# A change to a kernel

A Trainium2 kernel in Tile for eight cores. Each change is traced through the code before it is run; then its result is given, and at the end why.

## The inputs

From the reference program:

~~~python
D_MODEL = 1024
BATCH = 1
SEQ = 1024
DEPTH = 1
HEAD_DIM = 64
D_MIX = D_MODEL
DIFF_HEADS = (3 * D_MIX) // (8 * HEAD_DIM)
DIFF_DV = HEAD_DIM
DIFF_DK = HEAD_DIM // 2
DSA_HEADS = (3 * D_MIX) // (8 * HEAD_DIM)
DSA_DH = HEAD_DIM
DSA_LATENT = 2 * HEAD_DIM
N_IDX_HEADS = 8
D_IDX = 64
DSA_TOPK_MAX = 256
RET_HEADS = D_MIX // HEAD_DIM - DIFF_HEADS - DSA_HEADS
RET_DK = HEAD_DIM
RET_DV = HEAD_DIM
RET_CHUNK = 128
Q_BLOCK = 128
ROPE_BASE = 10000.0
NORM_EPS = 1e-6
NEG = -1e30
IDX_SCALE = (N_IDX_HEADS ** -0.5) * (D_IDX ** -0.5)
IN_SIZES = (
    DIFF_HEADS * 2 * DIFF_DK,
    DIFF_HEADS * 2 * DIFF_DK,
    DIFF_HEADS * DIFF_DV,
    DSA_HEADS * DSA_DH,
    DSA_LATENT,
    N_IDX_HEADS * D_IDX,
    D_IDX,
    N_IDX_HEADS,
    RET_HEADS * RET_DK,
    RET_HEADS * RET_DK,
    RET_HEADS * RET_DV,
    D_MIX,
)
IN_COLS = sum(IN_SIZES)
kernel_name = "hymba_style_diff_dsa_retention_trunk"
_drawn_inputs = setup_float32
def setup_float32(seed: int = 0) -> dict:
    key = jax.random.key(0)
    ks = jax.random.split(key, 11)
    f32 = jnp.float32
    x = jax.random.normal(ks[0], (BATCH, SEQ, D_MODEL), f32)
    attn_norm = 1.0 + 0.02 * jax.random.normal(ks[1], (DEPTH, D_MODEL), f32)
    w_in = jax.random.normal(ks[2], (DEPTH, D_MODEL, IN_COLS), f32) * D_MODEL ** -0.5
    diff_lambda = 0.1 * jax.random.normal(ks[3], (DEPTH, 4, DIFF_DK), f32)
    diff_norm = 1.0 + 0.02 * jax.random.normal(ks[4], (DEPTH, DIFF_DV), f32)
    kv_norm = 1.0 + 0.02 * jax.random.normal(ks[5], (DEPTH, DSA_LATENT), f32)
    w_uk = jax.random.normal(ks[6], (DEPTH, DSA_HEADS, DSA_DH, DSA_LATENT), f32) * DSA_LATENT ** -0.5
    w_uv = jax.random.normal(ks[7], (DEPTH, DSA_HEADS, DSA_LATENT, DSA_DH), f32) * DSA_LATENT ** -0.5
    ret_norm = 1.0 + 0.02 * jax.random.normal(ks[8], (DEPTH, RET_DV), f32)
    w_out = jax.random.normal(ks[9], (DEPTH, D_MIX, D_MODEL), f32) * (D_MIX ** -0.5) * (2 * DEPTH) ** -0.5
    final_norm = 1.0 + 0.02 * jax.random.normal(ks[10], (D_MODEL,), f32)
    return {"x": x, "attn_norm": attn_norm, "w_in": w_in, "diff_lambda": diff_lambda,
            "diff_norm": diff_norm, "kv_norm": kv_norm, "w_uk": w_uk, "w_uv": w_uv,
            "ret_norm": ret_norm, "w_out": w_out, "final_norm": final_norm}
def setup_float32(seed=0):
    import zlib
    import numpy as np
    out = dict(_drawn_inputs(seed))
    spreads = {}
    factors = {'attn_norm': 4.254,
     'diff_lambda': 3.831,
     'diff_norm': 8.0,
     'kv_norm': 8.0,
     'ret_norm': 8.0,
     'final_norm': 2.922}
    for name, (base, spread) in spreads.items():
        noise = np.random.default_rng([zlib.crc32(name.encode()), seed]).standard_normal(out[name].shape)
        drawn = base * np.exp(spread * noise) if base else spread * noise
        out[name] = __import__('jax').numpy.asarray(drawn.astype(out[name].dtype))
    for name, factor in factors.items():
        out[name] = (out[name] * factor).astype(out[name].dtype)
    return out
def setup_inputs():
    return {k: jnp.asarray(v).astype(jnp.bfloat16) for k, v in setup_float32(0).items()}
~~~

## The kernel

This version passes the check below. Parts that the changes do not touch are left out, as marked.

~~~python
import math
import ml_dtypes
import numpy as np
import concourse.bass as bass
from concourse import mybir
BF = mybir.dt.bfloat16
F32 = mybir.dt.float32
FH = mybir.dt.float16
A = mybir.AluOpType
AF = mybir.ActivationFunctionType
AX = mybir.AxisListType
NB = 16
C_DQ, C_DK, C_DV, C_SQ, C_CKV, C_IQ, C_IK, C_IW = 0, 384, 768, 1152, 1536, 1664, 2176, 2240
C_RQ, C_RK, C_RV, C_G, C_END = 2248, 2504, 2760, 3016, 4040
EPS = 1e-6
NEG = -1e30
def input_shard_spec():
    return {}
def tables():
    S = 1024
# ... lines 21 to 30 left out
    for c in range(8):
        tok = key[c]
        ks = key.reshape(-1)
# ... lines 34 to 43 left out
def kernel(tc, ins, outs):
    nc = tc.nc
    V, S, P, T = nc.vector, nc.scalar, nc.gpsimd, nc.tensor
    ALL = [list(range(8))]
# ... lines 48 to 53 left out
    with contextlib.ExitStack() as es:
        sb = es.enter_context(tc.sbuf_pool(name="sb", bufs=1))
        wk = es.enter_context(tc.sbuf_pool(name="wk", bufs=2))
        ps = es.enter_context(tc.psum_pool(name="ps", bufs=2))
        ET = mybir.EngineType
        def t_(shape, dt=F32, name=None, tag=None):
            return sb.tile(shape, dt, name=name, tag=tag or name)
        def mm(shape=(128, 512), dt=F32, name="mm"):
            return ps.tile(list(shape), dt, name=name, tag="mm", bufs=2)
        def acc(shape=(128, 512), dt=F32, name="acc"):
            return ps.tile(list(shape), dt, name=name, tag="acc", bufs=2)
        def s2():
            return ps.tile([128, 2, 512], F32, name="s2", tag="s2", bufs=2)
        ld = nc.sync.dma_start
        xv = ins["x"][0].rearrange("(j r i) d -> r j i d", j=8, r=8, i=NB)
        wv = ins["w_in"][0].rearrange("(k p) c -> p k c", p=128)
# ... lines 70 to 72 left out
        def wload(w, c0, c1, k0, k1):
            ld(out=w[:, k0:k1, :], in_=wv[:, k0:k1, c0:c1])
        def after(w, dep):
            V.tensor_copy(w, dep)
        es.enter_context(tc.manual_schedule(engines={ET.PE, ET.Activation, ET.DVE, ET.Pool, ET.SP}))
        ik_all = t_([128, 8, 2, 128], BF, "ik_all")
        c1 = tc.collective(replica_groups=ALL, shared_outs=[ik_all[:]], sems=1)
        cc1 = c1.__enter__()
        wA = wtile("wA", C_CKV, C_RQ)
        wload(wA, C_CKV, C_RQ, 0, 2)
        idf = t_([128, 128], F32, "idf")
        ld(out=idf[:], in_=ident_d[:])
        gcol8 = t_([8, 128], BF, "gcol8")
        ld(out=gcol8[:], in_=ins["attn_norm"][0].rearrange("(k p) -> k p", p=128))
        pid = nc.sync.partition_id()
        x_sb = t_([128, 1024], BF, "x_sb")
        ld(out=x_sb[:], in_=xv[bass.ds(pid, 1)].rearrange("r j i d -> (r j) i d"))
        wload(wA, C_CKV, C_RQ, 2, 5)
        wload(wA, C_CKV, C_RQ, 5, 8)
        fc = t_([128, 1536], F32, "fc")
        ld(out=fc[:, 0:1024], in_=ftab_d[bass.ds(pid, 1), :, 0:1024].rearrange("r p c -> (r p) c"))
        wB = wtile("wB", C_DK, C_SQ)
        wload(wB, C_DK, C_SQ, 0, 4)
        wload(wB, C_DK, C_SQ, 4, 8)
        small = t_([128, 1024 + 64 + 128 + 64 + 128], BF, "small")
        def bload(off, ap, n):
            ld(out=small[:, off:off + n], in_=ap.partition_broadcast(128))
# ... lines 100 to 104 left out
        ld(out=iot[:], in_=iot_d[:])
        bc = t_([128, 128 + NB], BF, "bc")
        ld(out=bc[:], in_=btab_d[bass.ds(pid, 1)].rearrange("r p c -> (r p) c"))
        wC = wtile("wC", C_RQ, C_G)
        wD = wtile("wD", C_DQ, C_DK)
        wE = wtile("wE", C_SQ, C_CKV)
        wG = wtile("wG", C_G, C_END)
        wO = t_([128, 8, 1024], BF, "wO")
        wuk = t_([128, 3, 128], BF, "wuk")
        wuv = t_([128, 6, 64], BF, "wuv")
        onesb = t_([128, 128], BF, "onesb")
        V.memset(onesb[:], 1.0)
        warm = t_([128, 512], BF, "warm")
        V.memset(warm[:], 0.0)
        S.activation(warm[0:1, 0:1], onesb[0:1, 0:1], AF.Exp)
# ... lines 120 to 127 stand in the diff
        mW = t_([128, 256], FH, "mW")
        iks = t_([128, 4, 64], BF, "iks")
        rqB = t_([128, 2, 2, 128], BF, "rqB")
        qD = t_([128, 4, 3, 128], FH, "qD")
        nmd = t_([128, 4, 96], BF, "nmd")
        V.memset(mT[96:128, 0:4, :], 1.0)
        V.memset(mV[:, 0:390], 1.0)
        V.memset(iks[:, 3, :], 0.0)
        V.memset(qD[:], 0.0)
        V.memset(rqB[:], 0.0)
        V.memset(nmd[:], 0.0)
        onesf = t_([128, 128], F32, "onesf")
        P.memset(onesf[:], 1.0)
        mhalf = t_([128, 16], F32, "mhalf")
        P.memset(mhalf[:], -0.5)
        epsc = t_([128, 1], F32, "epsc")
        P.memset(epsc[:], EPS)
# ... lines 145 to 148 left out
        pTs = [t_([128, 12, 128], FH, f"pT{k}") for k in range(4)]
        P.memset(pTs[3][:, :, 0:NB * 7], 0.0)
        P.memset(pTs[2][:, :, 0:NB * 6], 0.0)
        idb = t_([128, 128], BF, "idb")
        V.tensor_copy(idb[:], idf[:])
        idh = t_([128, 128], FH, "idh")
        V.tensor_copy(idh[:], idf[:])
        def rstd(out, ssq, scale, n):
            P.tensor_scalar(out, ssq, scale, EPS, A.mult, A.add)
            P.tensor_tensor(out, out, mhalf[:, :n], A.pow)
# ... lines 159 to 165 left out
        for _ in range(9):
            T.matmul(wp[:], onesb[:], warm[:], start=True, stop=True)
        junk = t_([128, 1024], BF, "junk")
# ... lines 169 to 174 left out
        id6 = t_([128, 6, 128], BF, "id6")
        P.tensor_copy(id6[:], idb[:].unsqueeze(1).to_broadcast([128, 6, 128]))
        xg = t_([128, 8, 128], F32, "xg")
        xh = t_([128, 8, 128], BF, "xh")
        xl = t_([128, 8, 128], BF, "xl")
        uT = t_([128, 8, 128], FH, "uT")
# ... lines 181 to 204 left out
        V.tensor_copy(iks[:, 0:2, :], ikf[:].unsqueeze(1).to_broadcast([128, 2, 64]))
        V.tensor_tensor(iks[:, 2, :], ikf[:], iks[:, 0, :], A.subtract)
        V.tensor_tensor(uT[:], xg[:], rb[:, :128].unsqueeze(1).to_broadcast([128, 8, 128]), A.mult)
        ikt = acc((128, 2, 128), BF, "ikt")
        for a in range(2):
            T.transpose(ikt[:, a, :], iks[:, 2 * a:2 * a + 2, :].rearrange("p a b -> p (a b)"), idb[:])
        iproj(iq_p, C_IQ, C_IK, 1, range(2, 8))
        ik_mine = t_([128, 2, 128], BF, "ik_mine")
        S.copy(ik_mine[:], ikt[:])
        n1 = cc1.remote_dma_broadcast_einops(ik_all[:].rearrange("p r a t -> p r (a t)"), ik_mine[:].rearrange("p a t -> p (a t)"),
                                             remote_sem=cc1.sems[0], repeat="R p f -> S p R f")
        cc1.wait_inc(cc1.sems[0], n1, acquire=[ik_all[:]])
        c1.__exit__(None, None, None)
        aT = t_([128, 8, 4, 128], FH, "aT", "wA")
        aV = t_([128, 8, 518], FH, "aV")
        c2 = tc.collective(replica_groups=ALL, shared_outs=[aT[:], aV[:]], sems=2)
        P.memset(pTs[1][:, :, 0:NB * 5], 0.0)
        P.memset(pTs[0][:, :, 0:NB * 4], 0.0)
        aw = t_([128, 8], F32, "aw")
        V.tensor_single_scalar(aw[:], ikw[:], -1.0, A.mult)
# ... lines 225 to 238 stand in the diff
        iqT = t_([128, 8, 128], BF, "iqT")
        csq = t_([128, 1], F32, "csq")
        S.activation(junk[:, 0:128], ck_p[:, 0:128], AF.Square, accum_out=csq[:])
# ... lines 242 to 319 stand in the diff
            k, c = (kA, c) if c < 4 else (kR, c - 5)
            return k[0:p1, c, j].rearrange("p r i -> p (r i)")
        rng = t_([128, 1], F32, "rng")
        V.tensor_tensor(rng[:], mx[:], lo[:], A.subtract)
        stp = t_([128, NR], F32, "stp")
        V.tensor_scalar(stp[:], c3[:], rng[:], None, A.mult)
        nst = t_([128, NR], F32, "nst")
        V.tensor_single_scalar(nst[:], stp[:], -1.0, A.mult)
        cnt = t_([128, 1], F32, "cnt")
        an = t_([128, 1], F32, "an")
        n2 = t_([128, 1], F32, "n2")
        mm_ = t_([128, 1], F32, "mm_")
        base = t_([128, 2], F32, "base")
        t1 = t_([128, 1], F32, "t1")
        V.scalar_tensor_tensor(n2[:], stp[:, 0:1], -2.0, lo[:], A.mult, A.subtract)
        V.tensor_tensor(t1[:], lo[:], stp[:, 0:1], A.add)
        def probes(r):
            S.activation(jf[:], score[:], AF.Sign, bias=n2[:], accum_out=an[:])
            V.tensor_scalar(jb[:], score[:], t1[:], None, A.is_ge, A.add, accum_out=cnt[:])
            V.scalar_tensor_tensor(base[:, 0:1], stp[:, r:r + 1], -2.0 / 3 if r < NR - 1 else -1.25, t1[:], A.mult, A.add)
            V.scalar_tensor_tensor(base[:, 1:2], stp[:, r:r + 1], 1.0 / 3 if r < NR - 1 else 1.25, t1[:], A.mult, A.subtract)
        def narrow(r):
            V.tensor_single_scalar(an[:], an[:], -512.0, A.is_ge)
            V.scalar_tensor_tensor(mm_[:], cnt[:], 256.0, an[:], A.is_ge, A.add)
            V.scalar_tensor_tensor(n2[:], mm_[:], nst[:, r:r + 1], base[:, 1:2], A.mult, A.add)
            V.scalar_tensor_tensor(t1[:], mm_[:], stp[:, r:r + 1], base[:, 0:1], A.mult, A.add)
        acd = t_([128, 12, 128], BF, "acd")
        def diff_scores(j, pr, p1):
            n = 128 - NB * j
            sp = s2()
            for b in range(2):
                c = 2 * pr + b
                T.matmul(sp[:, b, 0:3 * n], kT(c, j, p1), qD[0:p1, c, :, NB * j:128], start=True, stop=False)
                T.matmul(sp[:, b, 0:3 * n].rearrange("p (a t) -> p a t", a=3)[:, :, 0:NB], bc[:, 0:128],
                         id6[:, 0:3, NB * j:NB * j + NB], start=False, stop=True)
            return sp[:, :, 0:3 * n].rearrange("p b (a t) -> p b a t", a=3)
        def diff_max(j, pr):
            sv = diff_scores(j, pr, 96)
            dst = acd[:, 6 * pr:6 * pr + 6, NB * j:128].rearrange("p (b a) t -> p b a t", b=2)
# ... lines 359 to 365 stand in the diff
            if do[pr] is None:
                do[pr] = acc()
            sv = diff_scores(j, pr, 128)
            S.activation(pT[:, 6 * pr:6 * pr + 6, NB * j:128].rearrange("p (b a) t -> p b a t", b=2), sv, AF.Exp)
        def diff_pv(j, pr):
            pT = pTs[j % 4]
            for m in range(6):
                h = 3 * pr + m // 2
                T.matmul(do[pr][:, m * 65:(m + 1) * 65], pT[:, 6 * pr + m, :], aV[:, j, h * 65:h * 65 + 65],
                         start=(j == 7 and m == 0), stop=(j == 0), skip_group_check=True)
        rT = t_([128, 8, 4, 128], BF, "rT", "wC")
        def ret_scores(j):
            n = 128 - NB * j
            if j:
                P.memset(rT[:, j, :, 0:NB * j], 0.0)
            rp = mm()
            for c in range(2):
                T.matmul(rp[:, c * 2 * n:(c + 1) * 2 * n], kT(5 + c, j), rqB[:, c, :, NB * j:128], start=True, stop=True)
            S.copy(rT[:, j, :, NB * j:128], rp[:, 0:4 * n].rearrange("p (h t) -> p h t", h=4))
            dgv = rT[:, j, :, NB * j:NB * j + NB]
            P.tensor_tensor(dgv, dgv, bc[:, 128:].unsqueeze(1).to_broadcast([128, 4, NB]), A.mult)
# ... lines 387 to 404 stand in the diff
            ss = wk.tile([128, 6], F32, name="ss")
            V.tensor_reduce(ss[:, 0:n], sq2[:, 0:n], AX.X, A.add)
            rstd(ss[:, 0:n], ss[:, 0:n], 1.0 / 64, n)
            P.tensor_tensor(sq2[:, 0:n], o, gate, A.mult)
            P.tensor_tensor(dst, sq2[:, 0:n], ss[:, 0:n].unsqueeze(2).to_broadcast([128, n, 64]), A.mult)
        nv = t_([128, 2, 64], F32, "nv")
        lv = small[:, 1280:1408].rearrange("p (a b d) -> p a b d", a=2, b=2)
        lp = t_([128, 2, 32], F32, "lp")
        ls = t_([128, 2], F32, "ls")
        nlam = t_([128, 1], F32, "nlam")
        P.tensor_single_scalar(nv[:, 0, :], small[:, 1024:1088], 0.5 * 0.8, A.mult)
        P.tensor_single_scalar(nv[:, 1, :], small[:, 1216:1280], 0.5, A.mult)
        P.tensor_tensor(lp[:], lv[:, :, 0], lv[:, :, 1], A.mult)
        rqk = t_([128, 8, 2, 32], F32, "rqk")
        cosT = fc[:, 1024:1280].rearrange("p (h d) -> p h d", h=8)
        sinT = fc[:, 1280:1536].rearrange("p (h d) -> p h d", h=8)
# ... lines 421 to 426 left out
        def rotate(q):
            P.tensor_tensor(ra[:, q], rqk[:, q, 0], cosT[:, q], A.mult)
            P.tensor_tensor(rb1[:, q], rqk[:, q, 1], sinT[:, q], A.mult)
            P.tensor_tensor(ro[:, q, 0], ra[:, q], rb1[:, q], A.subtract)
            P.tensor_tensor(ra2[:, q], rqk[:, q, 0], sinT[:, q], A.mult)
            P.tensor_tensor(rb2[:, q], rqk[:, q, 1], cosT[:, q], A.mult)
            P.tensor_tensor(ro[:, q, 1], ra2[:, q], rb2[:, q], A.add)
        def p_sq():
            sq_p = mm()
            for c in range(3):
                for k in range(8):
                    T.matmul(sq_p[:, c * 128:(c + 1) * 128], wE[:, k, c * 128:(c + 1) * 128], uT[:, k, :],
                             start=(k == 0), stop=(k == 7))
            S.copy(sqT[:], sq_p[:, 0:384].rearrange("p (c t) -> p c t", c=3))
        def p_ql():
            for g in range(2):
                ql_p = mm()
                for m in range(3):
                    h = 2 * m + g
                    p0 = (h % 2) * 64
# ... lines 447 to 492 stand in the diff
        S.copy(mR[:], rt[:])
        r4, r5 = cc3.sems
        n4 = cc3.remote_dma_broadcast_einops(aR[:].rearrange("p r a t -> p r (a t)"), mR[:].rearrange("p a t -> p (a t)"),
                                             remote_sem=r4, repeat="R p f -> S p R f")
        n5 = cc3.remote_dma_broadcast_einops(aW[:], mW[:], remote_sem=r5, repeat="R (j i) f -> S (R i) j f",
                                             sizes={"j": 8, "i": NB})
# ... lines 499 to 511 stand in the diff
                c = 2 * pr + b
# ... lines 513 to 547 stand in the diff
        for a in range(2):
# ... lines 549 to 558 stand in the diff
        V.tensor_scalar(e_[:], an[:], 0.5, 256.5, A.mult, A.add)
        few = t_([128, 1], F32, "few")
        V.tensor_scalar(few[:], e_[:], -0.25, -1e29, A.is_lt, A.mult)
        V.tensor_single_scalar(e_[:], e_[:], 0.5, A.max)
        pen = t_([128, 8], F32, "pen")
        V.tensor_scalar(pen[:], iot[:], e_[:], -10 * NEG, A.is_gt, A.mult)
        V.tensor_tensor(pen[:], z8[:], pen[:], A.add)
        nthr = t_([128, 1], F32, "nthr")
        V.tensor_reduce(nthr[:], pen[:], AX.X, A.min)
        thr = t_([128, 1], F32, "thr")
# ... lines 569 to 673 stand in the diff
                T.matmul(ro_p[:, h * 64:(h + 1) * 64], rT[:, j, h, :], aW[:, j, h * 64:(h + 1) * 64],
# ... lines 675 to 736 stand in the diff
        nn = []
        for g in range(2):
            nn.append(cc4.remote_dma_broadcast_einops(oa[:, :, g, :], om[:, g, :], remote_sem=cc4.sems[g],
                                                      repeat="R (j i) f -> S (R i) j f", sizes={"j": 8, "i": NB}))
        for g in range(2):
            cc4.wait_inc(cc4.sems[g], nn[g], acquire=[oa[:, :, g, :]])
        c4.__exit__(None, None, None)
        for g in range(2):
            ld(out=ov[:, :, g, :], in_=oa[:, :, g, :])
~~~

## The check

Each version is built for the chip and then run in the instruction-level simulator with its race detector on. The run must end, and the outputs must be finite and agree with the reference within bounds. A version can fail by a data race, a semaphore race, a deadlock, NaN or inf, wrong values, a read of memory that it has not written, or a refusal by the build. The simulator fills memory that was never written with NaN and refuses most reads of bytes that still belong to an earlier tile. Tile gives a tile its slot at its first write; tiles of one tag take their slots in the order in which the code first writes them, while other ready work may be reordered; a deadlock over slots is found when the kernel is built.

## Change 1, to the kernel above

~~~diff
--- before.py
+++ after.py
@@ -120,8 +120,8 @@
         wp = acc()
         for _ in range(11):
             T.matmul(wp[:], onesb[:], warm[:], start=True, stop=True)
-        twos = t_([128, 128], FH, "twos")
-        V.memset(twos[:], 2.0)
+        eighth = t_([128, 1], FH, "eighth")
+        V.memset(eighth[:], 0.125)
         mT = t_([128, 4, 128], FH, "mT")
         mV = t_([128, 518], FH, "mV")
         mR = t_([128, 2, 128], BF, "mR")
@@ -225,14 +225,18 @@
         V.tensor_tensor(aw[:], aw[:], ikw[:], A.max)
         sg = t_([128, 8], F32, "sg")
         S.activation(sg[:], ikw[:], AF.Sign)
+        cbp = t_([128, 1024], BF, "cbp")
+        S.mul(cbp[:], fc[:, 0:1024], -2.0)
         iqs = t_([128, 8, 2, 64], BF, "iqs")
         iqv = iq_p[:].rearrange("p (h d) -> p h d", h=8)
         S.copy(iqs[:, :, 0, :], iqv)
+        after(wD[0:1, 0, 0:1], iqs[0:1, 0, 0, 0:1])
         V.tensor_tensor(iqs[:, :, 1, :], iqv, iqs[:, :, 0, :], A.subtract)
         ck_p = mm()
         for k in range(8):
             T.matmul(ck_p[:, 0:128], uT[:, k, :], wA[:, k, 0:128], start=(k == 0), stop=(k == 7))
         cc2 = c2.__enter__()
+        wload(wD, C_DQ, C_DK, 0, 8)
         iqt = acc((128, 8, 128), BF, "iqt")
         for h in range(8):
             T.transpose(iqt[:, h, :], iqs[:, h].rearrange("p a d -> p (a d)"), idb[:])
@@ -242,78 +246,75 @@
         crs = t_([128, 1], F32, "crs")
         rstd(crs[:], csq[:], 1.0 / 128, 1)
         S.copy(iqT[:], iqt[:])
+        V.scalar_tensor_tensor(mV[:, 390:518], ck_p[:, 0:128], crs[:], small[:, 1088:1216], A.mult, A.mult)
         dk_p = mm()
         for c in range(4):
             for k in range(8):
                 T.matmul(dk_p[0:96, c * 128:(c + 1) * 128], wB[:, k, c * 96:(c + 1) * 96], uT[:, k, :],
                          start=(k == 0), stop=(k == 7))
         S.copy(mT[0:96, 0:4, :], dk_p[0:96, :].rearrange("p (c t) -> p c t", c=4))
-        score = t_([128, 1024], F32, "score")
-        def head(h):
-            sp = s2()
-            for g in range(2):
-                T.matmul(sp[:, g, :], iqT[:, h, :], ik_all[:, g * 4:g * 4 + 4, 0, :], start=True, stop=False)
-                T.matmul(sp[:, g, :], iqT[:, h, :], ik_all[:, g * 4:g * 4 + 4, 1, :], start=False, stop=True)
-            rl = wk.tile([128, 1024], F32, name="rl")
-            S.activation(rl[:], sp[:].rearrange("p a b -> p (a b)"), AF.Relu, scale=aw[:, h:h + 1])
-            if h == 7:
-                S.mul(rls[:], rl[:], sg[:, 7:8])
-            else:
-                V.scalar_tensor_tensor(score[:], rl[:], sg[:, h:h + 1], fc[:, 0:1024] if h == 0 else score[:], A.mult, A.add)
-        rls = t_([128, 1024], F32, "rls")
-        head(0)
-        head(7)
-        dv_p = mm()
-        for k in range(8):
-            T.matmul(dv_p[:, 0:384], uT[:, k, :], wB[:, k, 384:768], start=(k == 0), stop=(k == 7))
-        S.copy(mV[:, 0:390].rearrange("p (h e) -> p h e", h=6)[:, :, 0:64], dv_p[:, 0:384].rearrange("p (h e) -> p h e", h=6))
-        V.scalar_tensor_tensor(mV[:, 390:518], ck_p[:, 0:128], crs[:], small[:, 1088:1216], A.mult, A.mult)
+        after(wC[0:1, 0, 0:1], mT[0:1, 0, 0:1])
         r2, r3 = cc2.sems
-        n2 = cc2.remote_dma_broadcast_einops(aT[:].rearrange("p r a t -> p r (a t)"), mT[:].rearrange("p a t -> p (a t)"),
-                                             remote_sem=r2, repeat="R p f -> S p R f")
-        n3 = cc2.remote_dma_broadcast_einops(aV[:], mV[:], remote_sem=r3, repeat="R (j i) f -> S (R i) j f",
-                                             sizes={"j": 8, "i": NB})
-        cc2.wait_inc(r2, n2, acquire=[aT[:]])
-        cc2.wait_inc(r3, n3, acquire=[aV[:]])
-        c2.__exit__(None, None, None)
-        aR = t_([128, 8, 2, 128], BF, "aR", "xg")
-        aW = t_([128, 8, 256], FH, "aW")
-        co3 = tc.collective(replica_groups=ALL, shared_outs=[aR[:], aW[:]], sems=2)
-        cc3 = co3.__enter__()
-        after(wD[0:1, 0, 0:1], mV[0:1, 0:1])
-        wload(wD, C_DQ, C_DK, 0, 8)
+        n2_ = cc2.remote_dma_broadcast_einops(aT[:].rearrange("p r a t -> p r (a t)"), mT[:].rearrange("p a t -> p (a t)"),
+                                              remote_sem=r2, repeat="R p f -> S p R f")
         ld(out=fc[:, 1024:1536], in_=ftab_d[bass.ds(pid, 1), :, 1024:1536].rearrange("r p c -> (r p) c"))
         wload(wC, C_RQ, C_G, 0, 4)
         wload(wC, C_RQ, C_G, 4, 8)
         wload(wE, C_SQ, C_CKV, 0, 8)
         ld(out=wuk[:], in_=ins["w_uk"][0].rearrange("(c p) d r -> (p d) c r", p=2))
         ld(out=wuv[:], in_=ins["w_uv"][0].rearrange("h r d -> r h d"))
-        for g in range(2):
-            ld(out=wG[:, 4 * g:4 * g + 4, :], in_=wv[:, 4 * g:4 * g + 4, C_G:C_END])
+        score = t_([128, 1024], F32, "score")
+        rls = t_([128, 1024], F32, "rls")
+        sums = {0: score, 1: score, 2: score, 3: rls, 4: score, 5: rls, 6: score}
+        def head(h):
+            sp = s2()
+            for g in range(2):
+                T.matmul(sp[:, g, :], iqT[:, h, :], ik_all[:, g * 4:g * 4 + 4, 0, :], start=True, stop=False)
+                T.matmul(sp[:, g, :], iqT[:, h, :], ik_all[:, g * 4:g * 4 + 4, 1, :], start=False, stop=True)
+            rl = rls if h == 7 else wk.tile([128, 1024], F32, name="rl")
+            S.activation(rl[:], sp[:].rearrange("p a b -> p (a b)"), AF.Relu, scale=aw[:, h:h + 1])
+            if h == 7:
+                P.tensor_scalar(rls[:], rls[:], sg[:, 7:8], None, A.mult)
+            else:
+                o = sums[h]
+                V.scalar_tensor_tensor(o[:], rl[:], sg[:, h:h + 1], fc[:, 0:1024] if h == 0 else o[:], A.mult, A.add)
+        for h in (0, 1, 7, 2, 3, 4, 5, 6):
+            head(h)
         kA = t_([128, 4, 8, 8, NB], FH, "kA", "wB")
         kR = t_([128, 2, 8, 8, NB], BF, "kR")
         def reorder(dst, src):
             P.tensor_copy(dst, src.rearrange("p r (j i) -> p j r i", j=8))
+        cc2.wait_inc(r2, n2_, acquire=[aT[:]])
         for c in range(4):
             reorder(kA[:, c], aT[:, :, c, :])
-        for h in range(1, 6):
-            head(h)
         dq_p = acc()
         for c in range(4):
             for k in range(8):
                 T.matmul(dq_p[0:96, c * 128:(c + 1) * 128], wD[:, k, c * 96:(c + 1) * 96], uT[:, k, :],
                          start=(k == 0), stop=(k == 7))
-        head(6)
         for a in range(3):
             S.mul(qD[a * 32:a * 32 + 32, :, a, :], dq_p[a * 32:a * 32 + 32, :].rearrange("p (c t) -> p c t", c=4), 32 ** -0.5)
-        cbp = t_([128, 1024], BF, "cbp")
-        S.mul(cbp[:], fc[:, 0:1024], -2.0)
+        dv_p = mm()
+        for k in range(8):
+            T.matmul(dv_p[:, 0:384], uT[:, k, :], wB[:, k, 384:768], start=(k == 0), stop=(k == 7))
+        S.copy(mV[:, 0:390].rearrange("p (h e) -> p h e", h=6)[:, :, 0:64], dv_p[:, 0:384].rearrange("p (h e) -> p h e", h=6))
+        n3_ = cc2.remote_dma_broadcast_einops(aV[:], mV[:], remote_sem=r3, repeat="R (j i) f -> S (R i) j f",
+                                              sizes={"j": 8, "i": NB})
+        cc2.wait_inc(r3, n3_, acquire=[aV[:]])
+        c2.__exit__(None, None, None)
+        aR = t_([128, 8, 2, 128], BF, "aR", "xg")
+        aW = t_([128, 8, 256], FH, "aW")
+        co3 = tc.collective(replica_groups=ALL, shared_outs=[aR[:], aW[:]], sems=2)
+        cc3 = co3.__enter__()
         mx = t_([128, 1], F32, "mx")
         V.tensor_tensor_reduce(score[:], score[:], rls[:], 1.0, -1e37, A.add, A.max, mx[:])
         lo = t_([128, 1], F32, "lo")
         jf = junk
         jb = t_([128, 1024], BF, "jb", "xl")
         V.tensor_tensor_reduce(jf[:], score[:], cbp[:], 1.0, 1e30, A.add, A.min, lo[:])
+        after(wG[0:1, 0, 0:1], mV[0:1, 0:1])
+        for g in range(2):
+            ld(out=wG[:, 4 * g:4 * g + 4, :], in_=wv[:, 4 * g:4 * g + 4, C_G:C_END])
         def kT(c, j, p1=128):
             if c == 4:
                 return cT[:, j, :]
@@ -359,7 +360,9 @@
             if j == 0:
                 S.copy(dst, sv)
             else:
-                V.tensor_tensor(dst, sv, dst, A.max)
+                tv = wk.tile([128, 2, 3, 128 - NB * j], BF, name="rl")
+                S.copy(tv[:], sv)
+                V.tensor_tensor(dst, tv[:], dst, A.max)
         do = [None, None]
         def diff_exp(j, pr):
             pT = pTs[j % 4]
@@ -387,18 +390,16 @@
         sqT = t_([128, 3, 128], FH, "sqT")
         qlT = t_([128, 6, 128], FH, "qlT")
         cT = t_([128, 8, 128], FH, "cT", "iqs")
-        gts = t_([128, 640], F32, "gts")
-        gbT = t_([128, 3, 128], F32, "gbT")
-        y = t_([128, 640], FH, "y")
+        gts = t_([128, 1024], F32, "gts")
+        y = t_([128, 1024], FH, "y")
         yT = t_([128, 8, 128], FH, "yT", "iqT")
-        def gate_rows(g, c0, c1):
+        def gate_rows(g):
             gp = mm()
-            n = c1 - c0
             for k in range(8):
-                T.matmul(gp[:, 0:n], uT[:, k, :], wG[:, k, c0:c1], start=(k == 0), stop=(k == 7))
-            th_ = wk.tile([128, 384], F32, name="th_")
-            S.activation(th_[:, 0:n], gp[:, 0:n], AF.Tanh, scale=0.5)
-            V.scalar_tensor_tensor(gts[:, g * 384:g * 384 + n], th_[:, 0:n], 1.0, gp[:, 0:n], A.add, A.mult)
+                T.matmul(gp[:], uT[:, k, :], wG[:, k, g * 512:(g + 1) * 512], start=(k == 0), stop=(k == 7))
+            th_ = wk.tile([128, 512], F32, name="rl")
+            S.activation(th_[:], gp[:], AF.Tanh, scale=0.5)
+            V.scalar_tensor_tensor(gts[:, g * 512:(g + 1) * 512], th_[:], 1.0, gp[:], A.add, A.mult)
         def head_norm(o, n, gate, dst):
             sq2 = wk.tile([128, 6, 64], F32, name="sq2")
             P.tensor_tensor(sq2[:, 0:n], o, o, A.mult)
@@ -447,46 +448,45 @@
                     T.matmul(ql_p[:, m * 128:(m + 1) * 128], wuk[p0:p0 + 64, h // 2, :], sqT[p0:p0 + 64, h // 2, :],
                              start=True, stop=True)
                 S.mul(qlT[:, g:6:2, :], ql_p[:, 0:384].rearrange("p (h t) -> p h t", h=3), 64 ** -0.5)
-        diff_max(0, 0)
-        diff_max(0, 1)
-        V.tensor_reduce(ls[:], lp[:], AX.X, A.add)
-        probes(0)
-        diff_max(1, 0)
-        diff_max(1, 1)
-        diff_max(2, 0)
-        narrow(0)
-        probes(1)
-        diff_max(2, 1)
-        diff_max(3, 0)
-        diff_max(3, 1)
-        narrow(1)
-        probes(2)
+        units = [(j, pr) for j in range(8) for pr in range(2)]
+        pos = [0]
+        def maxes(n):
+            for j, pr in units[pos[0]:pos[0] + n]:
+                diff_max(j, pr)
+            pos[0] += n
+        eu = [(j, pr) for j in range(7, -1, -1) for pr in range(2)]
+        epos = [0, 0]
+        def exps(n):
+            for _ in range(n):
+                if epos[0] < 16:
+                    diff_exp(*eu[epos[0]])
+                    epos[0] += 1
+                while epos[1] < epos[0] - 2:
+                    diff_pv(*eu[epos[1]])
+                    epos[1] += 1
+        def pvs():
+            while epos[1] < epos[0]:
+                diff_pv(*eu[epos[1]])
+                epos[1] += 1
         rqk_p = mm()
         for k in range(8):
             T.matmul(rqk_p[:], uT[:, k, :], wC[:, k, 0:512], start=(k == 0), stop=(k == 7))
+        maxes(2)
         S.copy(rqk[:], rqk_p[:].rearrange("p (h a d) -> p h a d", h=8, a=2))
         rotate(slice(4, 8))
-        diff_max(4, 0)
-        diff_max(4, 1)
-        diff_max(5, 0)
-        narrow(2)
-        probes(3)
+        probes(0)
+        V.tensor_reduce(ls[:], lp[:], AX.X, A.add)
+        maxes(3)
         rv_p = mm()
         for k in range(8):
             T.matmul(rv_p[:, 0:256], uT[:, k, :], wC[:, k, 512:768], start=(k == 0), stop=(k == 7))
         S.copy(mW[:], rv_p[:, 0:256])
-        diff_max(5, 1)
-        diff_max(6, 0)
-        diff_max(6, 1)
-        diff_max(7, 0)
-        diff_max(7, 1)
-        narrow(3)
-        probes(4)
-        at = ps.tile([128, 12, 128], BF, name="at", tag="s2", bufs=2)
-        for m in range(12):
-            T.transpose(at[:, m, :], acd[:, m, :], idb[:])
-        V.tensor_reduce(nmd[:, :, 0:67:33], at[:].rearrange("p (c a) t -> p c a t", c=4), AX.X, A.max, negate=True)
-        narrow(4)
+        narrow(0)
+        probes(1)
+        maxes(4)
+        narrow(1)
+        probes(2)
+        maxes(4)
         rt = mm((128, 2, 128), BF, "rt")
         for c in range(2):
             T.transpose(rt[:, c, :], rof[:, 256 + c * 128:384 + c * 128], idb[:])
@@ -499,13 +499,24 @@
         cc3.wait_inc(r4, n4, acquire=[aR[:]])
         cc3.wait_inc(r5, n5, acquire=[aW[:]])
         co3.__exit__(None, None, None)
-        rotate(slice(0, 4))
         for g in range(2):
             P.tensor_copy(wO[0:1, 4 * g, 0:1], mR[0:1, 0, 0:1])
             ld(out=wO[:, 4 * g:4 * g + 4, :], in_=wov[:, 4 * g:4 * g + 4, :])
         bload(0, ins["final_norm"][:], 1024)
-        probes(5)
+        rotate(slice(0, 4))
+        narrow(2)
+        probes(3)
+        maxes(3)
         p_sq()
+        narrow(3)
+        probes(4)
+        p_ql()
+        at = ps.tile([128, 12, 128], BF, name="at", tag="s2", bufs=2)
+        for m in range(12):
+            T.transpose(at[:, m, :], acd[:, m, :], idb[:])
+        V.tensor_reduce(nmd[:, :, 0:67:33], at[:].rearrange("p (c a) t -> p c a t", c=4), AX.X, A.max, negate=True)
+        gate_rows(0)
+        narrow(4)
         for pr in range(2):
             np_ = s2()
             for b in range(2):
@@ -513,35 +524,24 @@
                 for a in range(3):
                     T.matmul(np_[96:128, b, a * 128:(a + 1) * 128], nmd[:, c, a * 32:(a + 1) * 32], idb[:], start=True, stop=True)
             S.copy(qD[96:128, 2 * pr:2 * pr + 2, :, :], np_[96:128, :, 0:384].rearrange("p b (a t) -> p b a t", a=3))
+        probes(5)
+        exps(1)
+        gate_rows(1)
         narrow(5)
         probes(6)
-        diff_exp(7, 0)
-        diff_exp(7, 1)
-        p_ql()
-        diff_exp(6, 0)
-        diff_pv(7, 0)
-        narrow(6)
-        probes(7)
-        diff_exp(6, 1)
-        diff_pv(7, 1)
-        diff_exp(5, 0)
-        diff_pv(6, 0)
+        exps(2)
         ct = mm((128, 8, 128), FH, "ct")
         for j in range(8):
             T.transpose(ct[:, j, :], aV[:, j, 390:518], idh[:])
         S.copy(cT[:], ct[:])
-        narrow(7)
-        lo = t1
-        S.activation(jf[:], score[:], AF.Sign, bias=n2[:], accum_out=an[:])
-        z = t_([128, 1024], F32, "z", "ik_all")
-        V.tensor_scalar(z[:], score[:], lo[:], 3 * NEG, A.is_lt, A.mult)
-        V.tensor_tensor(z[:], z[:], score[:], A.subtract)
-        diff_exp(5, 1)
-        diff_pv(6, 1)
-        diff_exp(4, 0)
-        diff_pv(5, 0)
-        diff_exp(4, 1)
-        diff_pv(5, 1)
+        ga = gts[:, 0:384].rearrange("p (h d) -> p h d", h=6)
+        gb = gts[:, 384:768].rearrange("p (h d) -> p h d", h=6)
+        gc = gts[:, 768:1024].rearrange("p (h d) -> p h d", h=4)
+        P.tensor_tensor(gc, gc, nv[:, 1:2, :].to_broadcast([128, 4, 64]), A.mult)
+        P.tensor_tensor(ga, ga, nv[:, 0:1, :].to_broadcast([128, 6, 64]), A.mult)
+        narrow(6)
+        probes(7)
+        exps(2)
         rt2 = mm((128, 2, 128), BF, "rt2")
         for c in range(2):
             T.transpose(rt2[:, c, :], rof[:, c * 128:c * 128 + 128], idb[:])
@@ -549,10 +549,12 @@
             S.copy(rqB[a * 64:a * 64 + 64, :, a, :], rt2[a * 64:a * 64 + 64, :, :])
         for c in range(2):
             reorder(kR[:, c], aR[:, :, c, :])
-        diff_exp(3, 0)
-        diff_pv(4, 0)
-        diff_exp(3, 1)
-        diff_pv(4, 1)
+        narrow(7)
+        lo = t1
+        S.activation(jf[:], score[:], AF.Sign, bias=n2[:], accum_out=an[:])
+        z = t_([128, 1024], F32, "z", "ik_all")
+        V.tensor_scalar(z[:], score[:], lo[:], 3 * NEG, A.is_lt, A.mult)
+        V.tensor_tensor(z[:], z[:], score[:], A.subtract)
         z8 = t_([128, 8], F32, "z8")
         V.max(z8[:], z[:])
         e_ = t_([128, 1], F32, "e_")
@@ -569,105 +571,100 @@
         V.scalar_tensor_tensor(thr[:], nthr[:], -1.0, few[:], A.mult, A.add)
         maskb = t_([128, 8, 8, NB], BF, "maskb")
         V.tensor_scalar(maskb[:], score[:].rearrange("p (r j i) -> p j r i", r=8, j=8), thr[:], NEG, A.is_lt, A.mult)
-        diff_exp(2, 0)
-        diff_pv(3, 0)
-        diff_exp(2, 1)
-        diff_pv(3, 1)
+        exps(3)
+        ret_scores(0)
+        exps(1)
+        ret_scores(1)
+        exps(1)
+        ret_scores(2)
         S.activation(ls[:], ls[:], AF.Exp)
         P.tensor_tensor(nlam[:], ls[:, 1:2], ls[:, 0:1], A.subtract)
         P.tensor_single_scalar(nlam[:], nlam[:], -(0.8 - 0.6 * math.exp(0.0)), A.add)
-        diff_exp(1, 0)
-        diff_pv(2, 0)
-        diff_exp(1, 1)
-        diff_pv(2, 1)
         acs = t_([128, 6, 128], BF, "acs")
-        def dsa_scores(j, dm):
+        scA = t_([128, 2496], F32, "scA", "wA")
+        scB = t_([128, 960], F32, "scB", "wD")
+        sc = []
+        o = 0
+        for j in range(8):
+            if j == 4:
+                o = 0
+            n = 6 * (128 - NB * j)
+            sc.append((scA if j < 4 else scB)[:, o:o + n].rearrange("p (h t) -> p h t", h=6))
+            o += n
+        def dsa_max(j):
             n = 128 - NB * j
             sp = s2()
             mk = maskb[:, j].rearrange("p r i -> p (r i)")
             for b in range(2):
                 o = sp[:, b, 0:3 * n]
                 T.matmul(o, kT(4, j), qlT[:, 3 * b:3 * b + 3, NB * j:128], start=True, stop=False)
-                if dm is not None:
-                    T.matmul(o, onesb[:], dm[:, 3 * b:3 * b + 3, NB * j:128], start=False, stop=False)
                 T.matmul(o, mk, id6[:, 0:3, NB * j:128], start=False, stop=True)
-            return sp[:, :, 0:3 * n].rearrange("p b (a t) -> p b a t", a=3)
-        def dsa_max(j):
-            sv = dsa_scores(j, None)
+            sv = sp[:, :, 0:3 * n].rearrange("p b (a t) -> p b a t", a=3)
+            S.copy(sc[j].rearrange("p (b a) t -> p b a t", b=2), sv)
             dst = acs[:, :, NB * j:128].rearrange("p (b a) t -> p b a t", b=2)
             if j == 0:
-                S.copy(dst, sv)
+                V.tensor_copy(dst, sv)
             else:
                 V.tensor_tensor(dst, sv, dst, A.max)
-        dsa_max(0)
-        diff_exp(0, 0)
-        diff_pv(1, 0)
-        dsa_max(1)
-        diff_exp(0, 1)
-        diff_pv(1, 1)
-        dsa_max(2)
-        dsa_max(3)
-        ret_scores(0)
-        dsa_max(4)
-        ret_scores(1)
-        dsa_max(5)
-        diff_pv(0, 0)
-        dsa_max(6)
-        diff_pv(0, 1)
-        dsa_max(7)
-        ret_scores(2)
-        at2 = mm((128, 6, 128), BF, "at2")
-        for m in range(6):
-            T.transpose(at2[:, m, :], acs[:, m, :], idb[:])
+        for j in range(8):
+            if j in (1, 2, 3, 4, 5):
+                exps(1)
+            dsa_max(j)
+        exps(1)
+        pvs()
+        at2 = [None, None]
         nms = t_([128, 6], F32, "nms")
-        V.tensor_reduce(nms[:], at2[:], AX.X, A.max, negate=True)
         dm = t_([128, 6, 128], BF, "dm")
+        mb = s2()
         for b in range(2):
-            V.tensor_tensor(dm[:, 3 * b:3 * b + 3], id6[:, 0:3], nms[:, 3 * b:3 * b + 3].unsqueeze(2).to_broadcast([128, 3, 128]), A.mult)
-        ga = gts[:, 0:384].rearrange("p (h d) -> p h d", h=6)
-        gc = gts[:, 384:640].rearrange("p (h d) -> p h d", h=4)
-        gate_rows(0, 0, 384)
-        P.tensor_tensor(ga, ga, nv[:, 0:1, :].to_broadcast([128, 6, 64]), A.mult)
+            at2[b] = mm((128, 3, 128), BF, "at2")
+            for m in range(3):
+                T.transpose(at2[b][:, m, :], acs[:, 3 * b + m, :], idb[:])
+        for b in range(2):
+            h3 = slice(3 * b, 3 * b + 3)
+            V.tensor_reduce(nms[:, h3], at2[b][:], AX.X, A.max, negate=True)
+            V.tensor_tensor(dm[:, h3], id6[:, 0:3], nms[:, h3].unsqueeze(2).to_broadcast([128, 3, 128]), A.mult)
+            T.matmul(mb[:, b, 0:384], onesb[:], dm[:, h3], start=True, stop=True)
+        ol = s2()
+        lr = mm((128, 8))
+        def dsa_exp(j):
+            V.tensor_tensor(sc[j].rearrange("p (b a) t -> p b a t", b=2), sc[j].rearrange("p (b a) t -> p b a t", b=2),
+                            mb[:, :, 0:384].rearrange("p b (a t) -> p b a t", a=3)[:, :, :, NB * j:128], A.add)
+            S.activation(pTs[j % 4][:, 6 * (j // 4):6 * (j // 4) + 6, NB * j:128], sc[j], AF.Exp)
+        def dsa_pv(j):
+            pT = pTs[j % 4][:, 6 * (j // 4):6 * (j // 4) + 6]
+            for b in range(2):
+                T.matmul(ol[:, b, 0:384].rearrange("p (a t) -> p a t", a=3)[:, :, NB * j:128], aV[:, j, 390:518],
+                         pT[:, 3 * b:3 * b + 3, NB * j:128], start=(j == 0), stop=(j == 7), skip_group_check=True)
+            q0 = (0, 0, 0, 0, 64, 64, 96, 96)[j]
+            for h in range(6):
+                T.matmul(lr[q0:128, h:h + 1], pT[:, h, q0:128], eighth[:], start=(j == 0 and h == 0), stop=(j == 7),
+                         skip_group_check=True)
+        for j, q0 in ((5, 64), (7, 96)):
+            P.memset(pTs[j % 4][:, 6:12, q0:NB * j], 0.0)
+        dsa_exp(0)
+        dsa_exp(1)
+        for j in range(3, 8):
+            ret_scores(j)
+        dsa_pv(0)
         rd = t_([128, 2, 6], F32, "rd")
-        dt1 = t_([128, 2, 6, 64], F32, "dt1", "wD")
+        dt1 = t_([128, 2, 6, 64], F32, "dt1", "wE")
+        dsa_exp(2)
         for pr in range(2):
             dov = do[pr][:, 0:390].rearrange("p (m e) -> p m e", e=65)
             V.reciprocal(rd[:, pr], dov[:, :, 64])
+        for pr in range(2):
             rdo = rd[:, pr].rearrange("p (h c) -> p h c", c=2)[:, :, 1]
             V.tensor_scalar(rdo, rdo, nlam[:], None, A.mult)
+        dsa_pv(1)
+        dsa_exp(3)
+        for pr in range(2):
+            dov = do[pr][:, 0:390].rearrange("p (m e) -> p m e", e=65)
             V.tensor_tensor(dt1[:, pr], dov[:, :, 0:64], rd[:, pr].unsqueeze(2).to_broadcast([128, 6, 64]), A.mult)
+        dsa_pv(2)
         od = t_([128, 6, 64], F32, "od")
         dtv = dt1[:].rearrange("p b (h c) d -> p (b h) c d", c=2)
-        V.tensor_tensor(od[:], dtv[:, :, 0], dtv[:, :, 1], A.add)
-        gate_rows(1, 768, 1024)
-        P.tensor_tensor(gc, gc, nv[:, 1:2, :].to_broadcast([128, 4, 64]), A.mult)
-        gp = mm()
-        for c in range(3):
-            for k in range(8):
-                T.matmul(gp[:, c * 128:(c + 1) * 128], wG[:, k, 384 + c * 128:384 + (c + 1) * 128], uT[:, k, :],
-                         start=(k == 0), stop=(k == 7))
-        th_ = wk.tile([128, 384], F32, name="th_")
-        S.activation(th_[:], gp[:, 0:384], AF.Tanh, scale=0.5)
-        V.scalar_tensor_tensor(gbT[:].rearrange("p c t -> p (c t)"), th_[:], 1.0, gp[:, 0:384], A.add, A.mult)
-        for j in range(3, 8):
-            ret_scores(j)
-        head_norm(od[:], 6, ga, y[:, 0:384].rearrange("p (h d) -> p h d", h=6))
-        ol = [acc(), acc()]
-        lb = [None, None]
-        def dsa_exp(j):
-            n = 128 - NB * j
-            sv = dsa_scores(j, dm)
-            S.activation(pTs[j % 4][:, 0:6, 0:n].rearrange("p (b a) t -> p b a t", b=2), sv, AF.Exp)
-        def dsa_pv(j, which):
-            n = 128 - NB * j
-            for b in range(2):
-                if which == 1 and lb[b] is None:
-                    lb[b] = mm()
-                o, w = ((ol, aV[:, j, 390:518]), (lb, twos[:]))[which]
-                T.matmul(o[b][:, 0:384].rearrange("p (a t) -> p a t", a=3)[:, :, NB * j:128], w,
-                         pTs[j % 4][:, 3 * b:3 * b + 3, 0:n], start=(j == 0), stop=(j == 7), skip_group_check=True)
-        dsa_exp(0)
-        dsa_exp(1)
+        P.tensor_tensor(od[:], dtv[:, :, 0], dtv[:, :, 1], A.add)
         ro_p = mm()
         for j in range(8):
             for h in range(4):
@@ -675,62 +672,59 @@
                          start=(j == 0 and h == 0), stop=(j == 7), skip_group_check=True)
         orr = t_([128, 4, 64], F32, "orr")
         S.copy(orr[:], ro_p[:, 0:256].rearrange("p (h d) -> p h d", h=4))
-        head_norm(orr[:], 4, gc, y[:, 384:640].rearrange("p (h d) -> p h d", h=4))
+        dsa_exp(4)
+        dsa_pv(3)
+        head_norm(od[:], 6, ga, y[:, 0:384].rearrange("p (h d) -> p h d", h=6))
+        dsa_exp(5)
+        dsa_pv(4)
+        head_norm(orr[:], 4, gc, y[:, 768:1024].rearrange("p (h d) -> p h d", h=4))
         oa = t_([128, 8, 2, 512], BF, "oa", "wG")
         c4 = tc.collective(replica_groups=ALL, shared_outs=[oa[:]], sems=2)
         cc4 = c4.__enter__()
-        for j in range(2):
-            dsa_pv(j, 0)
-            dsa_pv(j, 1)
+        dsa_exp(6)
+        dsa_pv(5)
+        dsa_exp(7)
+        dsa_pv(6)
+        dsa_pv(7)
+        op = [acc(), acc()]
+        for g in range(2):
+            T.matmul(op[g][:], idb[:], x_sb[:, g * 512:(g + 1) * 512], start=True, stop=False)
+        def ytrans(ks):
+            yt = mm((128, 3, 128), FH, "yt")
+            for i, k in enumerate(ks):
+                T.transpose(yt[:, i, :], y[:, k * 128:(k + 1) * 128], idh[:])
+            S.copy(yT[:, ks[0]:ks[-1] + 1, :], yt[:, 0:len(ks), :])
+        def oproj(ks, last=False):
+            for g in range(2):
+                for k in ks:
+                    T.matmul(op[g][:], yT[:, k, :], wO[:, k, g * 512:(g + 1) * 512], start=False, stop=(last and k == ks[-1]))
         olT = t_([128, 6, 128], FH, "olT")
-        rl2 = t_([128, 2, 3, 128], F32, "rlb", "wE")
-        def divide(b, q0, q1):
-            lv_ = lb[b][:, 0:384].rearrange("p (a t) -> p a t", a=3)[:, :, q0:q1]
-            ov_ = ol[b][:, 0:384].rearrange("p (a t) -> p a t", a=3)[:, :, q0:q1]
-            V.reciprocal(rl2[:, b, :, q0:q1], lv_)
-            V.tensor_tensor(olT[:, 3 * b:3 * b + 3, q0:q1], ov_, rl2[:, b, :, q0:q1], A.mult)
-        for j in range(2, 8):
-            dsa_exp(j)
-            dsa_pv(j, 0)
-            dsa_pv(j, 1)
-            if j == 3:
-                divide(0, 0, 64)
-                divide(1, 0, 64)
-            elif j == 5:
-                divide(0, 64, 96)
-                divide(1, 64, 96)
-        divide(0, 96, 128)
-        divide(1, 96, 128)
-        yt = ps.tile([128, 5, 128], FH, name="yt", tag="s2", bufs=2)
-        for k in range(5):
-            T.transpose(yt[:, k, :], y[:, k * 128:(k + 1) * 128], idh[:])
-        S.copy(yT[:, 0:3, :], yt[:, 0:3, :])
-        S.copy(yT[:, 6:8, :], yt[:, 3:5, :])
-        op = s2()
+        for b in range(2):
+            S.mul(olT[:, 3 * b:3 * b + 3], ol[:, b, 0:384].rearrange("p (a t) -> p a t", a=3), 0.0625)
+        rl = t_([128, 6], F32, "rl_")
+        V.reciprocal(rl[:], lr[:, 0:6])
+        V.tensor_tensor(gb, gb, rl[:].unsqueeze(2).to_broadcast([128, 6, 64]), A.mult)
+        ob = mm()
+        for h in range(6):
+            T.matmul(ob[:, h * 64:h * 64 + 64], olT[:, h, :], wuv[:, h, :], start=True, stop=True, skip_group_check=True)
+        V.tensor_tensor(y[:, 384:768].rearrange("p (h d) -> p h d", h=6), ob[:, 0:384].rearrange("p (h d) -> p h d", h=6), gb, A.mult)
+        ytrans((0, 1, 2))
+        oproj((0, 1, 2))
+        ytrans((6, 7))
+        oproj((6, 7))
+        ytrans((3, 4, 5))
+        oproj((3, 4, 5), True)
+        fsq = t_([128, 3], F32, "fsq")
+        hn = t_([128, 1024], F32, "hn", "score")
+        om = t_([128, 2, 512], BF, "om", "xh")
+        frs = t_([128, 1], F32, "frs")
         for g in range(2):
-            T.matmul(op[:, g, :], idb[:], x_sb[:, g * 512:(g + 1) * 512], start=True, stop=False)
-        def oproj(k):
-            for g in range(2):
-                T.matmul(op[:, g, :], yT[:, k, :], wO[:, k, g * 512:(g + 1) * 512], start=False, stop=(k == 5))
-        for k in (0, 1, 2, 6, 7):
-            oproj(k)
-        ob = acc()
-        for h in range(6):
-            p0 = (h % 2) * 64
-            T.matmul(ob[p0:p0 + 64, (h // 2) * 128:(h // 2) * 128 + 128], wuv[:, h, :], olT[:, h, :], start=True, stop=True,
-                     skip_group_check=True)
-        for c in range(3):
-            V.tensor_tensor(yT[:, 3 + c, :], ob[:, c * 128:(c + 1) * 128], gbT[:, c, :], A.mult)
-        for k in (3, 4, 5):
-            oproj(k)
-        fsq = t_([128, 1], F32, "fsq")
-        S.activation(junk[:], op[:].rearrange("p a b -> p (a b)"), AF.Square, accum_out=fsq[:])
-        hn = t_([128, 1024], F32, "hn", "score")
-        for g in range(2):
-            V.tensor_tensor(hn[:, g * 512:(g + 1) * 512], op[:, g, :], small[:, g * 512:(g + 1) * 512], A.mult)
-        frs = t_([128, 1], F32, "frs")
-        rstd(frs[:], fsq[:], 1.0 / 1024, 1)
-        om = t_([128, 2, 512], BF, "om", "xh")
+            S.activation(junk[:, g * 512:(g + 1) * 512], op[g][:], AF.Square, accum_out=fsq[:, g:g + 1])
+            V.tensor_tensor(hn[:, g * 512:(g + 1) * 512], op[g][:], small[:, g * 512:(g + 1) * 512], A.mult)
+            if g == 0:
+                V.tensor_scalar(fsq[:, 2:3], fsq[:, 0:1], 1.0 / 1024, EPS, A.mult, A.add)
+        V.scalar_tensor_tensor(frs[:], fsq[:, 1:2], 1.0 / 1024, fsq[:, 2:3], A.mult, A.add)
+        P.tensor_tensor(frs[:], frs[:], mhalf[:, 0:1], A.pow)
         V.tensor_scalar(om[:, 0], hn[:, 0:512], frs[:], None, A.mult)
         S.mul(om[:, 1], hn[:, 512:1024], frs[:])
         ov = outs[0][0].rearrange("(j p) (g d) -> p j g d", p=128, g=2)
~~~

### Trace

1. Hunks in order.
 - `twos` gives way to `eighth` [128,1] FH.
 - `cbp`, the wD load and `mV[:, 390:518]` move earlier.
 - aT's broadcast precedes the heads. Heads run 0,1,7,2..6 into `score` and `rls`.
 - kA's reorder precedes dq_p, and dv_p, aV's broadcast and c2's exit follow dq_p. wG loads later.
 - `diff_max` goes through `tv` (tag rl).
 - `gts` and `y` widen to 1024, and `gate_rows` does two 512 halves.
 - maxes, probes, exps and pvs are reordered.
 - DSA scores are stored in scA (tag wA) and scB (tag wD), with the max added from `mb`. Row sums go to `lr`.
 - dt1 takes tag wE. The output tail uses acc `op`, mm `ob` and mm `yt`.

2. c2 hunk. `n2_` signals r2 and `n3_` signals r3, and each wait has its own semaphore and count. `cc2.wait_inc(r2, n2_, acquire=[aT[:]])` precedes `reorder(kA[:, c], aT...)`. The r3 wait precedes the first reads of aV (`diff_pv`, `ct`). Could the r2 wait block peers? It needs only peers' `n2_`, issued after mT, which depends on no later wait. Renaming to `n2_` leaves the tile `n2` intact.

3. Slot of wB. kA has tag "wB" with one buffer. Its first write, `reorder(kA[:, 0], ...)` on Pool, now stands before `T.matmul(dv_p[:, 0:384], uT[:, k, :], wB[:, k, 384:768]...)`. Does this cycle? kA's write waits for wB's release, hence for dv_p on PE.
 - PE before dv_p runs heads and dq_p. dq_p needs wD, uT and an acc slot.
 - Heads need s2 slots freed by Relu, then rl slots freed by V. Heads 3 and 5 need `rls` after Pool's `P.tensor_scalar(rls...)`, which precedes the reorder on Pool.
 - dv_p needs an mm slot. ck_p is freed by Activation's Square and V's mV write, and the latter needs Pool's `rstd(crs...)`, earlier still. dk_p is freed by `S.copy(mT...)`.
 So Pool waits on PE, and PE waits on nothing Pool issues after the reorder. No cycle exists if release follows the last traced accessor. This remains the most delicate place.

4. Loads. `after(wD..., iqs...)` waits for an Activation copy; `after(wC..., mT...)` waits for dk_p's copy; `after(wG..., mV...)` waits for dv_p's copy. Each sits on V behind work that needs none of those loads. wD is loaded before dq_p, wC before rqk_p, wG before `gate_rows(0)`. Every weight has a writer before its reader.

5. Heads. h=0 writes score = rl*sg+fc. h=1,2,4,6 add into score. h=7 writes rls through Relu and Pool's scaling, and 3 and 5 add into it. `V.tensor_tensor_reduce(score, score, rls...)` joins them. All eight count once. `cbp` reads fc[:,0:1024], which nothing overwrites.

6. Diff maxima. maxes(2,3,4,4,3)=16 units. Unit (0,·) writes all of acd first. Rounding to BF before the max gives the same result as after it, since rounding is monotone. `at` follows the last unit. tv at j=1 is 2·3·112·2=1344 B, and th_ is 2048 B, both inside rl's 4096 B slot. Probes and narrows still alternate 0 to 7.

7. exps: 1+2+2+3+1+1=10, five in the dsa_max loop, one after: 16. With lag two, the third call emits pv(7,0), and `pvs()` flushes the last. `diff_exp(3,0)` overwrites pTs[3] long after pv(7,0) in code. `do[0]` and `do[1]` take both acc slots at first pv, after dq_p is read.

8. pTs zeros for `lr`. For j=0..3, q0=0.
 - j=3 needs columns 0:48 of pTs[3] heads 0:6 zero. The memset covered 0:112, and diff_exp(7) and (3) wrote from 112 and 48. Zero remains.
 - j=1 needs 0:16 and j=2 needs 0:32, likewise.
 - j=4 in half 6:12 begins at 64=q0.
 - j=5 begins at 80, with 64:80 cleared by `P.memset(pTs[j % 4][:, 6:12, q0:NB * j], 0.0)`.
 - j=6 begins at 96=q0.
 - j=7 begins at 112, with 96:112 cleared.
 The memsets follow pvs() in code, so tile history orders them after diff reads.

9. `lr` accumulation. Only j=0,h=0 starts; it covers all 128 partitions. The Trainium skill's PSUM page says that clears the whole bank's bits over the quadrants written, so h=1..5 overwrite at j=0 and accumulate later. Outputs at 64 and 96 are whole quadrants with legal column positions. `ol` starts each of its two banks with full 384 columns.

10. Score store. scA is 768+672+576+480=2496 columns and scB 384+288+192+96=960, matching. scA 9984 B fits wA's 712·8·2=11392 B after aT's reorder. scB 3840 B fits wD's 6144 B after dq_p. dt1 3072 B fits wE after p_sq. `dm` is diagonal, so `onesb`ᵀ·dm broadcasts −max per query into mb; masked entries stay near −1e30 and their exp is 0.

11. PSUM slots late. s2: mb is written after dsa_max(7), ol at dsa_pv(0); no later s2 tile is requested. mm: at2 twice, ret_scores 3..7, then lr at its first write, then ro_p in the other slot, freed by `S.copy(orr...)`, then ob and yt. lr frees at `V.reciprocal(rl[:], lr[:, 0:6])`, which needs only dsa_pv(7). `op` takes acc after dt1 reads `do`. No cycle.

12. Two engines on one bank: `S.copy(sc...)` and V on sv, tanh and V on gp, Square and V on op. Are they ordered? These are single tiles, and same-bank pairs of two engines are serialised within a tensor. No V instruction has two PSUM tensors, and the Pool ones have none.

13. Scale. Before: ol/(2l). Now (ol/16)·(8/l)=ol/(2l). `ob` is [query, h·64+d] in head order, times gb=gts[:,384:768], then transposed to chunks 3..5. Chunks 6 and 7 come from y[:,768:1024], matching ret. ga and gc get nv once.

14. Tail. fsq2=fsq0/1024+EPS, frs=fsq1/1024+fsq2, power −0.5: correct. oproj orders 0,1,2,6,7,3,4,5, and the last one at k=5 stops.

15. SBUF space: gts +1536, y +768, gbT −1536, th_ −3072, twos shrinks. It falls.

16. Weighed: no fault found. The riskiest access is kA's first write before wB's last read. It is closed by the PE work before dv_p depending on no later Pool instruction. The remaining doubt is a slot deadlock at build. The forecast is a pass.

Verdict before the run: it passes the check (chance of passing: 76 in 100).

### Result

The version passed the check.

## Why change 1 passed

A near version failed with a data race:

~~~text
concourse.bass_interp.WorkerRaceCondition: Worker process crashed during simulation: 2 (exit code 1), 5 (exit code 1), 6 (exit code 1), 7 (exit code 1)
Worker 2 raised bass_rust.RaceCondition: Multi-core race on aT_292: prior op issued by core 1, current op issued by core 1 (detected on core 1)
READ(aT_292) without proper synchronization with prior op WRITE(aT_292) that updates collective_1_88 to 2, but this READ only waited on collective_1_88 >= 0.
[cut]
~~~

From that version to this one:

~~~diff
--- before.py
+++ after.py
@@ -285,4 +285,5 @@
         def reorder(dst, src):
             P.tensor_copy(dst, src.rearrange("p r (j i) -> p j r i", j=8))
+        cc2.wait_inc(r2, n2_, acquire=[aT[:]])
         for c in range(4):
             reorder(kA[:, c], aT[:, :, c, :])
@@ -300,5 +301,4 @@
         n3_ = cc2.remote_dma_broadcast_einops(aV[:], mV[:], remote_sem=r3, repeat="R (j i) f -> S (R i) j f",
                                               sizes={"j": 8, "i": NB})
-        cc2.wait_inc(r2, n2_, acquire=[aT[:]])
         cc2.wait_inc(r3, n3_, acquire=[aV[:]])
         c2.__exit__(None, None, None)
~~~

The easiest break is `reorder(kA[:, c], aT[:, :, c, :])`, which reads aT, a buffer that all eight cores fill by remote pushes. `cc2.wait_inc(r2, n2_, acquire=[aT[:]])` now stands directly above that loop. The settled rule is that wait_inc, called as here, itself holds no engine: it makes this core's later accesses to aT wait for the announced count. Its place in the code therefore decides which reads are covered.

The near version issued the same broadcast, but declared the r2 wait after `n3_`, below the loop. Its four reorders came first and took no wait for the announced r2 count. The message names a READ of aT that "only waited on collective_1_88 >= 0" against a WRITE that raises the count to 2, both issued by core 1. The reorders are that READ: no other line between the two places of the declaration reads aT. Only the r2 declaration moves between the two versions.

In the kernel before the change, both wait_inc calls stood above the reorders. aV needs its own declaration too, and `cc2.wait_inc(r3, n3_, acquire=[aV[:]])` still precedes `diff_pv` and `ct`.

The trace in hindsight. Step 2 decided it: it quoted the r2 line and placed it before the reorder, the real protection. Step 16 ranked the wB slot above this, though the near version's failure was at aT.

Step 7 is false if its calls are those of `exps`: "the third call emits pv(7,0)". `exps(1)` then `exps(2)` reach three units, so the second emits it; it holds for the third diff_exp.

Step 3 rested on a guess about releases ("if release follows the last traced accessor"). The pass settles that this build found no deadlock. Step 10 assumed wtile's dtype, whose definition is left out.

The pass says nothing of a chip.

To carry over. When a change moves reads of a collective's shared buffer or its wait_inc, check that the wait_inc acquiring that buffer stands above the first local read in code order, separately for each buffer and semaphore.
